# A change to a kernel

A Trainium2 kernel in raw Bass. Each change is traced through the code before it is run; then its result is given, and at the end why.

## The inputs

From the reference program:

~~~python
D_MODEL = 1024
BATCH = 1
SEQ = 256
DEPTH = 2
N_MIXERS = 2
N_HEADS = 16
HEAD_DIM = D_MODEL // N_HEADS
BLOCK_Q = 128
POOL_WINDOWS = (2, 4, 8, 16)
N_POOL_GROUPS = len(POOL_WINDOWS)
POOL_GROUP = D_MODEL // N_POOL_GROUPS
D_FF = 2816
PLE_DIM = 256
EPS = 1e-6
N_MIXERS_2 = 3
HEAD_DIM_2 = 64
N_HEADS_2 = D_MODEL // HEAD_DIM_2
D_FF_2 = 4 * D_MODEL
ROPE_THETA = 10000.0
NORM_EPS = 1e-6
NEG_INF = -1e30
NSA_KV_GROUPS = 4
NSA_CMP_LEN = 32
NSA_CMP_STRIDE = 16
NSA_CMP_HIDDEN = 4 * HEAD_DIM_2
NSA_SEL_LEN = 64
NSA_TOP_N = 16
NSA_WINDOW = 512
NSA_SEL_QBLOCK = 32
NSA_FORCE_BONUS = 1000.0
FOX_QBLOCK = 128
SWA_KV_HEADS = 2
SWA_WINDOW = 128
BAND_QBLOCK = 128
N_LAYERS_A = len(range(0, DEPTH, N_MIXERS_2))
N_LAYERS_B = len(range(1, DEPTH, N_MIXERS_2))
N_LAYERS_C = len(range(2, DEPTH, N_MIXERS_2))
_drawn_inputs = setup_inputs
def setup_inputs(seed=0):
    out = dict(first_inputs(seed))
    for name, value in second_inputs(seed + 1).items():
        if name != "x":
            out[name + "_2"] = value
    return out
def setup_inputs(seed=0):
    import zlib
    import numpy as np
    out = dict(_drawn_inputs(seed))
    spreads = {}
    factors = {'q_norm': 4.208, 'k_norm': 4.619, 'norm_ple': 5.321}
    for name, (base, spread) in spreads.items():
        noise = np.random.default_rng([zlib.crc32(name.encode()), seed]).standard_normal(out[name].shape)
        drawn = base * np.exp(spread * noise) if base else spread * noise
        out[name] = jnp.asarray(drawn.astype(out[name].dtype))
    for name, factor in factors.items():
        out[name] = (out[name] * factor).astype(out[name].dtype)
    return out
~~~

## The kernel

This version passes the check below. Parts that the changes do not touch are left out, as marked.

~~~python
from contextlib import ExitStack
import numpy as np
import concourse.bass as bass
from concourse import mybir
P = 128
TOKENS, DM = 256, 1024
TT = TOKENS // P
KC = DM // P
HEADS, DH = 16, 64
PAIRS = HEADS // 2
SLOT_HEAD = (0, 2, 1, 3)
GROUPS = 4
HG = HEADS // GROUPS
PLE = 256
D_FF, D_MLP = 2816, 4096
FFN_BLOCKS = D_FF // 256
MLP_BLOCKS = D_MLP // 256
HID = 4 * 256 + 8
HC = 2
WINDOWS = (2, 4, 8, 16)
CMP_LEN, CMP_STRIDE = 32, 16
NCMP = (TOKENS - CMP_LEN) // CMP_STRIDE + 1
NWIN = GROUPS * NCMP
CPAD = 32
# ... lines 25 to 28 left out
UNIT = 2048
RAW, RING = 3, 6
MLP_TURN, MLP_TURNS = 6, 2
FFN_U = 3 * FFN_BLOCKS
MLP_U = 2 * MLP_BLOCKS
STAGES = [
# ... lines 35 to 53 left out
QKV = 0
QT, KT = 6144, 8192
SQUARES = 4096
ACT_AT = 10240
# ... lines 58 to 71 left out
        self.sem = ctx.enter_context(nc.semaphore(name))
        self.free = free
        self.seen = {}
    def due(self, who, step=1, turn=None):
        v = self.seen.get(who, 0 if who == "pe" else self.free) + step
        self.seen[who] = v
        if turn is not None:
            v = v + turn.i * turn.each[self]
        return self.sem, v
class Turn:
    def __init__(self, i, each, units):
        self.i, self.each, self.units = i, each, units
def network_kernel(nc, stream, x_in, consts_in, cols_in, p_in, count_in, table_in, out):
    f32, f32r = mybir.dt.float32, mybir.dt.float32r
    ALU, ACT, AX = mybir.AluOpType, mybir.ActivationFunctionType, mybir.AxisListType
    stages = STAGES
    starts, units_total = [], 0
    norm_of, norms_total = [], 0
    for kind, n in stages:
# ... lines 91 to 95 left out
    with ctx:
# ... lines 97 to 99 left out
        w_hi, w_lo = sb("w_hi", RING * UNIT, f32r), sb("w_lo", RING * UNIT, f32r)
        X = sb("X", KC * TOKENS)
        hT_hi, hT_lo = sb("hT_hi", KC * TOKENS, f32r), sb("hT_lo", KC * TOKENS, f32r)
        hid_hi, hid_lo = sb("hid_hi", HID, f32r), sb("hid_lo", HID, f32r)
        arena = sb("arena", NARENA)
        sil = sb("sil", TT * 512)
# ... lines 106 to 110 left out
        ps = ctx.enter_context(nc.psum_tensor("ps", [P, 8 * 512], f32))
        def bank(b, a=0, n=512):
            return ps[:, b * 512 + a:b * 512 + a + n]
        def at(off, n):
            return arena[:, off:off + n]
        def f(ap):
            return ap.bitcast(f32)
# ... lines 118 to 126 left out
        HIDK, HIDV = at(NSA_WIN + 1024, 256), at(ACT_AT, 1024)
# ... lines 128 to 139 left out
        def chunk(t, c, n=1):
            return t[:, c * TOKENS:(c + n) * TOKENS]
# ... lines 142 to 151 left out
        def lhs(t, c, tok):
            return t[:, c * TOKENS + tok * P:c * TOKENS + (tok + 1) * P]
        def unit_cols(t, u, a, n):
            s = (u % RING) * UNIT
            return t[:, s + a:s + a + n]
        ident = K("ident")
        var, rstd = stat[:, 0:TT], stat[:, 4:4 + TT]
# ... lines 159 to 161 left out
        row_squares, half_var = stat[:, 24:28], stat[:, 28:30]
        nmax, rsum, coefs = stat[:, 80:96], stat[:, 96:112], stat[:, 112:128]
        cq = stat[:, 128:160]
        def S(name, free=0):
            return Signal(nc, ctx, name, free)
        cols_in_done, const_in, x_in_done = S("cols_in_done"), S("const_in"), [S(f"x_in_done{i}") for i in range(2)]
        row_in, out_done = S("row_in"), S("out_done")
        raw_in = [S(f"raw_in{r}") for r in range(RAW)]
        hi_done, lo_done, unit_used = S("hi_done"), S("lo_done"), S("unit_used")
        x_ready, normed, squares_ready = S("x_ready"), S("normed"), S("squares_ready")
        copied_act, copied_dve, turned = S("copied_act"), S("copied_dve"), S("turned")
        post_rstd = S("post_rstd")
        squares_added, sums_full = S("squares_added"), S("sums_full")
# ... lines 175 to 180 stand in the diff
        p_hi_done, p_ready, sg_ready = S("p_hi_done"), S("p_ready"), S("sg_ready")
        u_hi_done, pool_full, pooled = S("u_hi_done"), S("pool_full"), S("pooled")
        sq_ready, ssq_ready, rstdq_ready, qn_ready = S("sq_ready"), S("ssq_ready"), S("rstdq_ready"), S("qn_ready")
        qk_full, tr_act, tr_dve = S("qk_full"), S("tr_act"), S("tr_dve")
        z_full, z_used, l_ready, l_used, nst_raw, nst_ready = S("z_full"), S("z_used"), S("l_ready"), S("l_used"), S("nst_raw"), S("nst_ready")
        after_full, warg_ready, w_raw, w_ready = S("after_full"), S("warg_ready"), S("w_raw"), S("w_ready")
        s_full, s_used, max_ready, p_done = S("s_full"), S("s_used"), S("max_ready"), S("p_done")
        t_full, tA_done, tB_done = S("t_full"), S("tA_done"), S("tB_done")
        coef_ready, pA_ready, pB_ready = S("coef_ready"), S("pA_ready"), S("pB_ready")
        zeros_ready = S("zeros_ready")
        cos_done, rot_full, rope_done, dup_full, dup_act, dup_dve = (
            S("cos_done"), S("rot_full"), S("rope_done"), S("dup_full"), S("dup_act"), S("dup_dve"))
        gatesT_ready, hidT_full, hidcV_ready, hid_cmp = S("gatesT_ready"), S("hidT_full"), S("hidcV_ready"), S("hid_cmp")
        gates_ready, win_tmp, win_hi, win_ready = S("gates_ready"), S("win_tmp"), S("win_hi"), S("win_ready")
        hidc_ready, cmp_full, cmp_kv = S("hidc_ready"), S("cmp_full"), S("cmp_kv")
        c_taken, forget_hi, forget_split = S("c_taken"), S("forget_hi"), S("forget_split")
# ... lines 197 to 207 left out
        def _(sp):
            view = stream.rearrange("(n r) p c -> n r p c", r=RAW)
            def first(r):
# ... lines 211 to 222 left out
            for b in range(4):
                sp.wait_ge(x_ready.sem, KC * (len(stages) - 1) + 2 * b + 2)
# ... lines 225 to 227 left out
        def _(pe):
            me = "pe"
            def unit_ready(u, t=None):
                pe.wait_ge(lo_done.sem, u + 1 + (t.i * t.units if t else 0))
            def three(dst, a_hi, a_lo, b_hi, b_lo, start, stop, begun=None):
                mm = nc.tensor.matmul(dst, a_hi, b_hi, start=start, stop=False, skip_group_check=True)
                if begun:
                    mm.then_inc(begun.sem, 1)
                nc.tensor.matmul(dst, a_hi, b_lo, start=False, stop=False, skip_group_check=True)
                return nc.tensor.matmul(dst, a_lo, b_hi, start=False, stop=stop, skip_group_check=True)
            def columns(us, fresh=False, mid={}, own=None):
                per = KC // len(us)
                b0 = 2 * (blocks_done[me] % 3) if own is None else own
# ... lines 241 to 245 left out
                for k in range(KC):
# ... lines 247 to 251 left out
                    if fresh:
                        pe.wait_ge(*hT_ready.due(me))
# ... lines 254 to 259 left out
                    if k % per == per - 1:
                        mm.then_inc(unit_used.sem, 1)
# ... lines 262 to 265 left out
            def up(us, b0, tiles, full, fresh, t=None, mid={}):
                per = KC // len(us)
                for k in range(KC):
                    if k in mid:
                        mid[k]()
                    u = us[k // per]
                    if k % per == 0:
                        unit_ready(u, t)
                    if fresh:
                        pe.wait_ge(*hT_ready.due(me))
                    for m in range(tiles):
                        mm = tile3(half(b0, m), u, ((k % per) * tiles + m) * P, chunk(hT_hi, k), chunk(hT_lo, k),
                                   k == 0 and m % 2 == 0, k == KC - 1)
                        if full and (k, m) == (KC - 1, 1):
                            mm.then_inc(full.sem, 1)
                    if k % per == per - 1:
                        mm.then_inc(unit_used.sem, 1)
            def project(u):
                pe.wait_ge(*hT_ready.due(me, GROUPS))
                for k in range(KC):
                    for m in range(KC):
# ... lines 287 to 291 left out
                        if (k, m) in ((3, 3), (3, KC - 1), (KC - 1, 4), (KC - 1, KC - 1)):
                            mm.then_inc(unit_used.sem, 1)
                        elif k == KC - 1 and m % 2 == 1:
                            mm.then_inc(acc_full.sem, 1)
            def project_rows(u, k, hi, lo, mid={}):
                for b in range(4):
# ... lines 298 to 305 left out
                    if (k, b) in ((3, 1), (3, 3), (KC - 1, 3)):
                        mm.then_inc(unit_used.sem, 1)
                    elif k == KC - 1:
                        mm.then_inc(acc_full.sem, 1)
            def turn_rows():
                for hf in range(2):
                    pe.wait_ge(*copied_act.due(me))
                    pe.wait_ge(*copied_dve.due(me))
                    for c in range(4 * hf, 4 * hf + 4):
                        for tok in range(TT):
                            mm = nc.tensor.transpose(bank(4 + c // 2, c % 2 * TOKENS + tok * P, P), at(tok * DM + c * P, P), ident)
                        if c % 2 == 1:
                            mm.then_inc(turned.sem, 1)
            def spread(b):
                pe.wait_ge(*rstd_ready.due(me))
                for tok in range(TT):
                    mm = nc.tensor.matmul(bank(b, TOKENS + tok * P, P), rstd[:, tok:tok + 1].broadcast_to((P, P)), ident, start=True, stop=True, skip_group_check=True)
                mm.then_inc(rstd_full.sem, 1)
            def sums(s):
                if s:
                    pe.wait_ge(x_ready.sem, KC * s)
                else:
                    pe.wait_ge(const_in.sem, 16)
                squares_ready.due(me, 4)
                pe.wait_ge(*squares_added.due(me))
# ... lines 331 to 340 stand in the diff
                                       first and c == 0 and m % 2 == 0, last and c == HC - 1)
                    if b == 3:
                        mm.then_inc(unit_used.sem, 1)
                    elif last:
                        mm.then_inc(acc_full.sem, 1)
            def down_rows(u, h, first, last, t=None, free=None):
                unit_ready(u, t)
                pe.wait_ge(*hid_split.due(me, turn=t))
                for b in range(4):
                    if free and b == 2:
                        pe.wait_ge(*free)
                    for c in range(HC):
                        a = c * DM + b // 2 * 512
                        mm = three(out_bank(b), lhs(hid_hi, h + c, b % 2), lhs(hid_lo, h + c, b % 2), unit_cols(w_hi, u, a, 512),
                                   unit_cols(w_lo, u, a, 512), first and c == 0, last and c == HC - 1)
                    if b == 3:
                        mm.then_inc(unit_used.sem, 1)
# ... lines 358 to 377 stand in the diff
                    if k == 0:
                        unit_ready(u0 + 1)
                    pe.wait_ge(*hT_ready.due(me))
                    for j in range(2):
                        for m in range(2):
                            mm = tile3(half(j, m), u0 + j, (2 * k + m) * P, chunk(hT_hi, k), chunk(hT_lo, k), k == 0 and m == 0, k == KC - 1)
                        if k == KC - 1:
                            mm.then_inc(unit_used.sem, 1)
                sums(s)
                up([u0 + 2], 2, 2, None, False, mid={5: lambda: spread(7)})
                down_rows(u0 + 3, 0, True, False)
                u = u0 + 4
                with pe.Fori(0, MLP_TURNS) as i:
                    t = Turn(i, {hid_split: MLP_TURN}, 2 * MLP_TURN)
                    for b in range(MLP_TURN):
                        up([u + 2 * b], b % 3, 2, None, False, t)
# ... lines 394 to 400 left out
            def columns_t(us, fresh=False, mid={}):
                b0 = 2 * (blocks_done[me] % 3)
# ... lines 403 to 411 left out
            def stick(s, u0):
# ... lines 413 to 483 left out
            def softmax_attention(jobs, q_of, k_of, v_of, prologue, v_ready=None):
                heads_before = hT_ready.seen[me]
                def scores(n):
# ... lines 487 to 489 left out
                    b0 = 3 if n == 1 else 0
# ... lines 491 to 518 left out
                def weighted(n):
                    g, br = jobs[n]
                    first = n == 0 or jobs[n - 1][0] != g
                    last = n == len(jobs) - 1 or jobs[n + 1][0] != g
# ... lines 523 to 658 left out
            def nsa(s, u0):
# ... lines 660 to 691 left out
                for kv, (hi, lo) in enumerate(((hid_hi, hid_lo), (hT_hi, hT_lo))):
                    pe.wait_ge(*win_ready.due(me))
                    for jj in range(CMP_LEN // 2):
# ... lines 695 to 700 left out
                        if jj % 8 == 7:
                            mm.then_inc(unit_used.sem, 1)
# ... lines 703 to 734 left out
                pe.wait_ge(*hT_ready.due(me, GROUPS))
                for k in range(KC):
                    project_rows(u0 + 15, k, chunk(hT_hi, k), chunk(hT_lo, k))
            def pool(s, u0):
# ... lines 739 to 746 left out
                for c in range(KC):
# ... lines 748 to 755 left out
                    if c == KC - 1:
                        mm.then_inc(unit_used.sem, 1)
                    elif c % 2 == 1:
                        mm.then_inc(pool_full.sem, 1)
                ug = u0 + 5
                unit_ready(ug)
                for g in range(4):
                    pe.wait_ge(*hT_ready.due(me))
                    for m in (2 * g, 2 * g + 1):
                        for c in range(2):
                            mm = tile3(half(4, m), ug, (g * 2 + c) * 256 + (m % 2) * P, pooled_chunk(hid_hi, hT_hi, g, c), pooled_chunk(hid_lo, hT_lo, g, c),
                                       c == 0 and m % 2 == 0, c == 1)
                    mm.then_inc((acc_full if g < 3 else unit_used).sem, 1)
            def ple(s, u0):
                up([u0, u0 + 1], 0, 4, gu_full, True, mid={6: lambda: sums(s)})
# ... lines 771 to 777 stand in the diff
                                   c == 0 and m % 2 == 0, c == 1)
                    if m % 2 == 1:
                        mm.then_inc((acc_full if m < KC - 1 else unit_used).sem, 1)
            for s, ((kind, _), u0) in enumerate(zip(stages, starts)):
                {"ffn": ffn, "mlp": mlp, "stick": stick, "ple": ple, "pool": pool, "nsa": nsa, "fox": fox}[kind](s, u0)
                if kind in POST:
                    turn_rows()
        @block.scalar
        def _(act):
            me = "act"
            def split_to(n, t=None):
                n = min(n, units_total)
                while split[me] < n:
                    u = split[me]
                    split[me] += 1
                    more = t.i * t.units if t else 0
                    act.wait_ge(raw_in[u % RAW].sem, 16 * (u // RAW + 1) + (t.i * (16 * t.units // RAW) if t else 0))
                    if u >= RING:
                        act.wait_ge(unit_used.sem, u - RING + 1 + more)
                    r = u % RAW
                    nc.scalar.activation(unit_cols(w_hi, u, 0, UNIT), raw[:, r * UNIT:(r + 1) * UNIT], ACT.Copy).then_inc(hi_done.sem, 1)
            def step(ins):
                ins.then_inc(act_step.sem, 1)
                act.wait_ge(*act_step.due(me))
            def prepare(s):
                if s and stages[s - 1][0] == "ple":
                    act.wait_ge(unit_used.sem, starts[s] - 1)
                for b in range(4):
# ... lines 806 to 808 left out
                    for c in (2 * b, 2 * b + 1):
                        if s > 0:
                            act.wait_ge(*x_ready.due(me))
                        nc.scalar.activation(chunk(hT_hi, c), xs(c), ACT.Copy, scale=C("gains", s * KC + c, 1)).then_inc(hT_hi_done.sem, 1)
                    nc.scalar.activation(at(SQUARES + b * 512, 512), xs(2 * b, 2), ACT.Square).then_inc(squares_ready.sem, 1)
            def norm_rows(end):
                split_to(end + 4)
                for b in range(4):
                    if b < 3:
                        act.wait_ge(*acc_full.due(me))
                    else:
                        act.wait_ge(unit_used.sem, end)
                    nc.scalar.activation(at(SQUARES + b * 512, 512), out_bank(b), ACT.Square, accum_out=row_squares[:, b:b + 1]).then_inc(squares_ready.sem, 1)
                act.wait_ge(*post_rstd.due(me))
# ... lines 823 to 850 stand in the diff
            def mlp(s, u0):
                def one(j, used, ahead, t=None, free=None):
                    more = t.i * t.units if t else 0
                    act.wait_ge(unit_used.sem, used + more)
                    nc.scalar.activation(sil[:, 0:512], bank(j % 3), ACT.Relu).then_inc(silu_done.sem, 1)
                    split_to(ahead - 1, t)
                    act.wait_ge(*hid_ready.due(me, turn=t))
                    if free is not None:
                        act.wait_ge(unit_used.sem, free + more)
                    nc.scalar.activation(chunk(hid_hi, j % 2 * HC, HC), at(ACT_AT, 512), ACT.Copy).then_inc(hid_hi_done.sem, 1)
                    split_to(ahead, t)
                one(0, u0 + 1, u0 + 6)
                one(1, u0 + 2, u0 + 7)
                one(2, u0 + 3, u0 + 8, free=u0 + 4)
# ... lines 865 to 873 left out
            def evacuate(dst, parts=1, own=None):
# ... lines 875 to 877 left out
                nc.scalar.activation(dst, src if parts == 1 else src.rearrange("p (s d) -> p s d", s=parts), ACT.Copy, scale=rstd[:, 0:1]).then_inc(proj_free[0].sem, 1)
            def transposed_high(n):
                act.wait_ge(*hT_full.due(me))
                nc.scalar.activation(chunk(hT_hi, 2 * n, 2), bank(6 + n % 2), ACT.Copy).then_inc(hT_hi_done.sem, 1)
            def stick(s, u0):
                act.wait_ge(rstd_ready.sem, norm_of[s] + 1)
                for i in range(2):
                    for b, off in enumerate((0, DM)):
# ... lines 886 to 888 left out
                        if b == 1:
                            for half in range(2):
                                act.wait_ge(*qk_full.due(me))
                                nc.scalar.activation(at(i * DM + QT + half * 512, 512), bank(6 + half), ACT.Copy, scale=q_gain8).then_inc(tr_act.sem, 1)
                        for tok in range(TT):
                            act.wait_ge(*proj_free[tok].due(me))
                        nc.scalar.activation(at(ACT_AT, DM), at(off, DM), ACT.Square).then_inc(sq_ready.sem, 1)
# ... lines 896 to 902 left out
                def copy(n):
                    act.wait_ge(*z_full.due(me))
                    nc.scalar.activation(LOGW[n][0], ps[:, 0:1024], ACT.Copy)
                    nc.scalar.activation(LOGW[n][1], bank(2), ACT.Copy).then_inc(z_used.sem, 1)
# ... lines 907 to 938 left out
            def softmax_attention(jobs, between):
                def exponentials(n):
# ... lines 941 to 945 left out
                    for s in range(HG):
                        for qt in range(TT):
                            e = at(s0 + s * 256, 256) if qt else at(s0 + 1024 + s * P, P)
                            c, to = m0 + qt * HG + s, m0 + qt * HG + SLOT_HEAD[s]
                            ins = nc.scalar.activation(e, e, ACT.Exp, bias=nmax[:, c:c + 1], accum_out=rsum[:, to:to + 1])
                    ins.then_inc(p_done.sem, 1)
                exponentials(0)
                for n in range(len(jobs) + 1):
# ... lines 954 to 957 left out
                    if n < len(jobs):
                        act.wait_ge(*t_full.due(me))
                        w = 256 if jobs[n][1] == "cmp" else 1024
                        nc.scalar.activation(at(3072, w), ps[:, 3 * 512:3 * 512 + w], ACT.Copy).then_inc(tA_done.sem, 1)
                    if n == len(jobs) or n and jobs[n][0] != jobs[n - 1][0]:
                        transposed_high(jobs[n - 1][0])
            def fox(s, u0):
# ... lines 965 to 972 left out
                nc.scalar.activation(FORGET, MINUS_C, ACT.Copy).then_inc(forget_hi.sem, 1)
                def values(g):
                    act.wait_ge(unit_used.sem, u0 + 4 + 3 * g)
                    for tok in range(TT):
                        ins = nc.scalar.activation(at(QKV + 4096 + tok * DM + g * 256, 256), bank(4 + (3 * g + 2) % 4, tok * 256, 256), ACT.Copy, scale=rstd[:, tok:tok + 1])
                    ins.then_inc(v_taken.sem, 1)
                def exponentials():
                    act.wait_ge(*max_ready.due(me))
                    for s in range(HG):
                        for qt in range(TT):
                            e = at(s * 256, 256) if qt else at(1024 + s * P, P)
                            c, to = qt * HG + s, qt * HG + SLOT_HEAD[s]
                            ins = nc.scalar.activation(e, e, ACT.Exp, bias=nmax[:, c:c + 1], accum_out=rsum[:, to:to + 1])
                    ins.then_inc(p_done.sem, 1)
                def copy_transposed():
                    act.wait_ge(*t_full.due(me))
                    nc.scalar.activation(at(3072, 1024), ps[:, 0:1024], ACT.Copy).then_inc(tA_done.sem, 1)
                def heads_high(g):
                    if g != 1:
                        act.wait_ge(*hT_full.due(me))
                    nc.scalar.activation(heads_chunk(hid_hi, hT_hi, 2 * g, 2), HEADS_1 if g == 1 else bank(3), ACT.Copy).then_inc(hT_hi_done.sem, 1)
                def heads_aside():
                    act.wait_ge(*hT_full.due(me))
                    nc.scalar.activation(HEADS_1, bank(3), ACT.Copy).then_inc(aside_done.sem, 1)
# ... lines 997 to 1023 left out
            def nsa(s, u0):
                split_to(u0 + 9)
                for b in range(2):
# ... lines 1027 to 1029 left out
                    nc.scalar.activation(dst[DH:P, :, 0:TOKENS - 1], src[DH:P, :, 1:TOKENS], ACT.Copy).then_inc(dup_act.sem, 1)
                split_to(u0 + 13)
                act.wait_ge(*win_tmp.due(me))
                nc.scalar.activation(hid_hi[:, 0:NWIN * 16], at(NSA_WIN, NWIN * 16), ACT.Copy).then_inc(win_hi.sem, 1)
# ... lines 1034 to 1036 left out
                act.wait_ge(unit_used.sem, u0 + 11)
                act.wait_ge(*win_tmp.due(me))
                nc.scalar.activation(hT_hi[:, 0:NWIN * 16], at(NSA_WIN + NWIN * 16, NWIN * 16), ACT.Copy).then_inc(win_hi.sem, 1)
                act.wait_ge(*scaled.due(me))
# ... lines 1041 to 1043 left out
                for kv in range(2):
                    act.wait_ge(unit_used.sem, u0 + 13 + 2 * kv)
                    nc.scalar.activation(HIDC[0:NWIN, kv * CMP_HID:(kv + 1) * CMP_HID], bank(4 + kv, 0, CMP_HID)[0:NWIN], ACT.Silu).then_inc(hidc_ready.sem, 1)
# ... lines 1047 to 1049 left out
                for fc in range(2):
                    ins = nc.scalar.activation(HIDK[:, fc * P:(fc + 1) * P].rearrange("p (g c) -> p g c", g=GROUPS)[:, :, 0:NCMP],
                                               bank(6, fc * 64, NWIN).rearrange("p (g c) -> p g c", g=GROUPS), ACT.Copy)
                ins.then_inc(hid_cmp.sem, 1)
                softmax_attention(NSA_JOBS, {5: lambda: split_to(u0 + 18)})
                split_to(u0 + 21)
            def pool(s, u0):
                act.wait_ge(rstd_ready.sem, norm_of[s] + 1)
                for b in range(2):
                    b0 = 2 * (blocks_done[me] % 3)
                    blocks_done[me] += 1
                    act.wait_ge(*proj_full.due(me))
                    for tok in range(TT):
                        if b or tok:
                            act.wait_ge(unit_used.sem, u0 + 2 * b + 2)
                        nc.scalar.activation(pool_u(hid_hi, hT_hi, b, tok, 0, 512), bank(b0 + tok), ACT.Copy, scale=rstd[:, tok:tok + 1]).then_inc(u_hi_done.sem, 1)
                    if b == 0:
                        split_to(u0 + 8)
                for g in range(4):
                    act.wait_ge(*pooled.due(me))
                    nc.scalar.activation(pooled_chunk(hid_hi, hT_hi, g, 0, 2), at(2048 + g * 512, 512), ACT.Copy).then_inc(hT_hi_done.sem, 1)
                split_to(u0 + 9)
            def ple(s, u0):
                nc.scalar.preload_act_table(ACT.Sigmoid)
                for q in range(4):
                    act.wait_ge(*scaled.due(me))
                    nc.scalar.activation(at(q * 512, 512), at(q * 512, 512), ACT.Sigmoid).then_inc(sg_ready.sem, 1)
                    if q == 1:
                        split_to(u0 + 7)
            nc.scalar.preload_act_table(ACT.Silu)
            act.wait_ge(cols_in_done.sem, 16)
            nc.scalar.activation(q_gain8, C("q_gain"), ACT.Copy, scale=QSCALE).then_inc(proj_free[0].sem, 3)
            for s, ((kind, n), u0) in enumerate(zip(stages, starts)):
                if kind == "ple":
                    act.wait_ge(*row_in.due(me, 16))
                    act.wait_ge(unit_used.sem, u0 - 1)
                    nc.scalar.activation(chunk(hid_hi, 0, 2), at(9216, 512), ACT.Copy).then_inc(p_hi_done.sem, 1)
                prepare(s)
                if s == 0:
                    act.wait_ge(const_in.sem, 16)
                    nc.scalar.activation(hid_hi[:, HID - 8:HID], ident[:, 0:8], ACT.Copy)
# ... lines 1091 to 1101 left out
        def _(dve):
            me = "dve"
            def split_to(n, t=None):
                n = min(n, units_total)
                while split[me] < n:
                    u = split[me]
                    split[me] += 1
                    dve.wait_ge(hi_done.sem, u + 1 + (t.i * t.units if t else 0))
                    r = u % RAW
                    nc.vector.tensor_tensor(unit_cols(w_lo, u, 0, UNIT), raw[:, r * UNIT:(r + 1) * UNIT], f(unit_cols(w_hi, u, 0, UNIT)),
                                            ALU.subtract).then_inc(lo_done.sem, 1)
            def step(ins):
                ins.then_inc(dve_step.sem, 1)
                dve.wait_ge(*dve_step.due(me))
            def low(s, first, n=2):
                for c in range(first, first + n):
                    dve.wait_ge(*hT_hi_done.due(me))
                    nc.vector.scalar_tensor_tensor(chunk(hT_lo, c), xs(c), C("gains", s * KC + c, 1), f(chunk(hT_hi, c)), ALU.mult, ALU.subtract).then_inc(hT_ready.sem, 1)
# ... lines 1120 to 1124 left out
                nc.vector.tensor_tensor(at(SQUARES, TOKENS), at(SQUARES, TOKENS), at(SQUARES + TOKENS, TOKENS), ALU.add).then_inc(squares_added.sem, 1)
            def mean_square(b):
                dve.wait_ge(*sums_full.due(me))
                nc.vector.tensor_scalar(var, ps[:, b * 512:b * 512 + TT * P:P], 1.0 / DM, EPS, ALU.mult, ALU.add).then_inc(var_ready.sem, 1)
            def take_rstd(b):
                dve.wait_ge(*rstd_full.due(me))
                nc.vector.tensor_copy(R, bank(b, TOKENS, TOKENS)).then_inc(rstd_read.sem, 1)
                dve.wait_ge(*rstd_read.due(me))
            def by_token(n):
                return R.unsqueeze(1).broadcast_to((P, n, TOKENS))
            def chunked(ap):
                return ap.rearrange("p (c t) -> p c t", t=TOKENS)
            def times_rstd(dst, src, scale=None):
                if scale is None:
# ... lines 1139 to 1171 stand in the diff
                        one(2 + b, u + 3 * b, t)
                for sig, n in each.items():
                    sig.due(me, n * 3)
# ... lines 1175 to 1181 stand in the diff
                    dve.wait_ge(*silu_done.due(me, turn=t))
                    times_rstd(second, sil[:, 0:512]).then_inc(second_scaled.sem, 1)
                    dve.wait_ge(*second_scaled.due(me, turn=t))
                    if j:
                        dve.wait_ge(*hid_split.due(me, turn=t))
                    nc.vector.tensor_tensor(at(ACT_AT, 512), second, second, ALU.mult).then_inc(hid_ready.sem, 1)
                    split_to(ahead - 1, t)
                    dve.wait_ge(*hid_hi_done.due(me, turn=t))
                    h = j % 2 * HC
                    nc.vector.tensor_tensor(chunk(hid_lo, h, HC), at(ACT_AT, 512), f(chunk(hid_hi, h, HC)), ALU.subtract).then_inc(hid_split.sem, 1)
                    split_to(ahead, t)
                split_to(u0 + 5)
                mean_square(7)
                take_rstd(7)
                one(0, u0 + 6)
# ... lines 1197 to 1199 left out
                each = {silu_done: MLP_TURN, second_scaled: MLP_TURN, hid_hi_done: MLP_TURN, hid_split: MLP_TURN}
# ... lines 1201 to 1210 left out
            def add_to_x(s, kind, end, post):
                more = s + 1 < len(stages)
                if kind in POST:
# ... lines 1214 to 1218 left out
                    nc.vector.scalar_tensor_tensor(var, row_squares[:, 2:4], 1.0 / DM, half_var, ALU.mult, ALU.add).then_inc(var_ready.sem, 1)
                    acc_full.due(me, 3)
                    dve.wait_ge(*post_rstd.due(me))
                    for b in (1, 3):
                        nc.vector.tensor_scalar(rows_of_out(b), out_bank(b), rstd[:, 1:2], None, ALU.mult).then_inc(copied_dve.sem, 1)
                    def add(c):
                        if c % 2 == 0:
                            dve.wait_ge(*turned.due(me))
                        nc.vector.scalar_tensor_tensor(xs(c), bank(4 + c // 2, (c % 2) * TOKENS, TOKENS), C("post_gains", post * KC + c, 1), xs(c),
                                                       ALU.mult, ALU.add).then_inc(x_ready.sem, 1)
# ... lines 1229 to 1236 left out
                for b in range(4):
# ... lines 1238 to 1240 left out
                    else:
                        dve.wait_ge(unit_used.sem, end)
                    if kind == "ple":
                        dve.wait_ge(*sg_ready.due(me))
                        step(nc.vector.tensor_tensor(at(b * 512, 512), at(b * 512, 512), acc, ALU.mult))
                        ins = nc.vector.tensor_tensor(xb, xb, at(b * 512, 512), ALU.add)
                    elif kind == "ffn":
                        ins = nc.vector.scalar_tensor_tensor(xb, acc, 0.5, xb, ALU.mult, ALU.add)
                    elif kind == "stick":
                        ins = nc.vector.tensor_tensor(xb, acc, xb, ALU.add)
                    else:
                        for c in (2 * b, 2 * b + 1):
                            ins = nc.vector.scalar_tensor_tensor(xs(c), bank(4 + b, (c % 2) * TOKENS, TOKENS), C("pool_scale", c, 1), xs(c), ALU.mult, ALU.add)
                    ins.then_inc(x_ready.sem, 2)
# ... lines 1255 to 1258 left out
            def evacuate(dst, done, parts=1, own=None):
                dve.wait_ge(unit_used.sem, done)
# ... lines 1261 to 1264 left out
                nc.vector.tensor_scalar(dst, src, rstd[:, 1:2], None, ALU.mult).then_inc(proj_free[1].sem, 1)
            def evacuate_t(dsts, done, scale=None):
                b0 = 2 * (blocks_done[me] % 3)
                blocks_done[me] += 1
                dve.wait_ge(*proj_full.due(me))
                times_rstd(dsts[0], bank(b0), scale).then_inc(proj_free[0].sem, 1)
                dve.wait_ge(unit_used.sem, done)
                times_rstd(dsts[1], bank(b0 + 1), scale).then_inc(proj_free[1].sem, 1)
            def transposed_low(g):
                dve.wait_ge(*hT_hi_done.due(me))
                nc.vector.tensor_tensor(chunk(hT_lo, 2 * g, 2), bank(6 + g % 2), f(chunk(hT_hi, 2 * g, 2)), ALU.subtract).then_inc(hT_ready.sem, 1)
            def stick(s, u0):
                def keys(i):
                    for half in range(2):
                        dve.wait_ge(*qk_full.due(me))
                        nc.vector.tensor_scalar(at(i * DM + KT + half * 512, 512), bank(6 + half), C("k_gain"), None, ALU.mult).then_inc(tr_dve.sem, 1)
                mean_square(7)
                proj_full.due(me, 6)
                dve.wait_ge(rstd_ready.sem, norm_of[s] + 1)
                for i in range(2):
                    for b, off in enumerate((0, DM)):
# ... lines 1286 to 1292 left out
                        nc.vector.tensor_reduce(ssq, at(ACT_AT, DM).rearrange("p (a d) -> p a d", d=DH), AX.X, ALU.add).then_inc(ssq_ready.sem, 1)
                        split_to(u0 + 6 + 4 * i + 2 * b)
                        dve.wait_ge(*rstdq_ready.due(me))
                        nc.vector.tensor_tensor(rows, rows, rstdq.unsqueeze(2).broadcast_to((P, HEADS, DH)), ALU.mult).then_inc(qn_ready.sem, 1)
# ... lines 1297 to 1301 left out
                def stay(n):
                    dve.wait_ge(*l_ready.due(me))
                    for nst, z, l in zip(NST[n % 2], LOGW[n], LOGS):
                        ins = nc.vector.scalar_tensor_tensor(nst, z, 0.0, l, ALU.max, ALU.add)
                    ins.then_inc(nst_raw.sem, 1)
                def log_sigmoid(n):
                    dve.wait_ge(*nst_raw.due(me))
                    for z, l in zip(LOGW[n], LOGS):
                        ins = nc.vector.scalar_tensor_tensor(z, z, 0.0, l, ALU.min, ALU.subtract)
# ... lines 1311 to 1334 left out
            def softmax_attention(jobs, gates, early, spare={}):
# ... lines 1336 to 1338 left out
                def masked_scores(n):
# ... lines 1340 to 1342 left out
                    b0 = 3 if n == 1 else 0
                    if br == "cmp":
                        S = at(s0, 256)
# ... lines 1346 to 1348 left out
                        for t in range(TT):
                            ins = nc.vector.tensor_tensor(s4[:, t], c4[:, t], m3[:, t].unsqueeze(1).broadcast_to((P, HG, CPAD)), ALU.add)
# ... lines 1351 to 1359 left out
                    ins = nc.vector.tensor_tensor(sB, bank(b0 + 2).rearrange("p (h k) -> p h k", h=HG),
# ... lines 1361 to 1365 left out
                def weights(n):
# ... lines 1367 to 1374 left out
                    ins = nc.vector.tensor_tensor(c3, c3, gates[:, :, HG * g:HG * (g + 1), ("cmp", "slc", "win").index(br)], ALU.mult)
# ... lines 1376 to 1402 left out
            def fox(s, u0):
# ... lines 1404 to 1407 left out
                def masked_scores(g):
                    dve.wait_ge(*s_full.due(me))
                    for s in range(HG):
                        h = HG * g + SLOT_HEAD[s]
                        nc.vector.scalar_tensor_tensor(at(s * 256, 256), A(0, s, 0, 256), cq[:, HEADS + h:HEADS + h + 1], K("mask"), ALU.add, ALU.add)
                        ins = nc.vector.scalar_tensor_tensor(at(1024 + s * P, P), bank(2, s * P, P), cq[:, h:h + 1], K("mask", P, P), ALU.add, ALU.add)
# ... lines 1414 to 1476 left out
            def nsa(s, u0):
# ... lines 1478 to 1522 left out
                def hidden_values():
# ... lines 1524 to 1526 left out
                    for fc in range(2):
                        dst = HIDV[:, fc * 512:(fc + 1) * 512].rearrange("p (g r c) -> p g r c", g=GROUPS, r=HG)
                        for g in range(GROUPS):
                            ins = nc.vector.tensor_copy(dst[:, g, :, 0:NCMP], bank(7, fc * 64 + g * NCMP, NCMP).unsqueeze(1).broadcast_to((P, HG, NCMP)))
# ... lines 1531 to 1542 left out
            def pool(s, u0):
# ... lines 1544 to 1546 left out
                for b in range(2):
                    b0 = 2 * (blocks_done[me] % 3)
# ... lines 1549 to 1599 left out
        def _(pool):
# ... lines 1601 to 1623 left out
            def nsa():
# ... lines 1625 to 1635 left out
                def windows(kv, sig):
# ... lines 1637 to 1639 left out
                    for g in range(GROUPS):
# ... lines 1641 to 1644 left out
                        ins = nc.gpsimd.tensor_tensor(dst[:, q:half], src[:, 0:CMP_STRIDE:2, 1:NCMP + 1], pos[:, q:half], ALU.add)
# ... lines 1646 to 1729 left out
def ffn_units(gu, down):
    up = [as_units(chunks(np.concatenate([gu[:, 256 * j:256 * (j + 1)], gu[:, D_FF + 256 * j:D_FF + 256 * (j + 1)]], axis=1)))
          for j in range(FFN_BLOCKS)]
    return interleave(up, [as_units(chunks(down[256 * j:256 * (j + 1)])) for j in range(FFN_BLOCKS)])
def mlp_units(w_up, w_down):
    up = [as_units(chunks(w_up[:, 256 * j:256 * (j + 1)])) for j in range(MLP_BLOCKS)]
    down = [as_units(chunks(w_down[256 * j:256 * (j + 1)])) for j in range(MLP_BLOCKS)]
# ... lines 1737 to 1770 left out
def nsa_tables():
# ... lines 1772 to 1775 left out
    first = (i % DH < 32)[:, None]
# ... lines 1777 to 1798 left out
def kernel(**inputs):
# ... lines 1800 to 1802 left out
    units = []
# ... lines 1804 to 1844 left out
~~~

## The check

Each version is built for the chip and then run in the instruction-level simulator with its race detector on. The run must end, and the outputs must be finite and agree with the reference within bounds. A version can fail by a data race, a semaphore race, a deadlock, NaN or inf, wrong values, a read of memory that it has not written, or a refusal by the build. The simulator fills memory that was never written with NaN and refuses most reads of bytes that still belong to an earlier tile.

## Change 1, to the kernel above

~~~diff
--- before.py
+++ after.py
@@ -175,6 +175,7 @@
         var_ready, rstd_ready, rstd_full, rstd_read = S("var_ready"), S("rstd_ready"), S("rstd_full"), S("rstd_read")
         hT_full, hT_hi_done, hT_ready = S("hT_full"), S("hT_hi_done"), S("hT_ready")
         gu_full, scaled, silu_done, second_scaled = S("gu_full"), S("scaled"), S("silu_done"), S("second_scaled")
+        rows_ready, rows_turned = S("rows_ready"), S("rows_turned")
         hid_ready, hid_hi_done, hid_split = S("hid_ready"), S("hid_hi_done"), S("hid_split")
         acc_full = S("acc_full")
         proj_full, proj_free = S("proj_full"), [S("proj_free0", 3), S("proj_free1", 3)]
@@ -331,10 +332,12 @@
                 for tok in range(TT):
                     mm = nc.tensor.matmul(bank(7, tok * P, P), at(SQUARES + tok * P, P), K("ones"), start=tok == 0, stop=True, skip_group_check=True)
                 mm.then_inc(sums_full.sem, 1)
-            def down(u, h, first, last, t=None):
+            def down(u, h, first, last, t=None, mid={}):
                 unit_ready(u, t)
                 pe.wait_ge(*hid_split.due(me, turn=t))
                 for b in range(4):
+                    if b in mid:
+                        mid[b]()
                     for c in range(HC):
                         for m in (2 * b, 2 * b + 1):
                             mm = tile3(half(4, m), u, c * DM + m * P, chunk(hid_hi, h + c), chunk(hid_lo, h + c),
@@ -358,20 +361,44 @@
                     elif last:
                         mm.then_inc(acc_full.sem, 1)
             def ffn(s, u0):
-                def one(j, u, t=None, mid={}):
-                    up([u, u + 1], 2 * (j % 2), 4, gu_full, j == 0, t, mid)
+                def up_rows(us, b0, fresh, t, mid):
+                    for k in range(KC):
+                        if k in mid:
+                            mid[k]()
+                        u, a = us[k // 4], k % 4 * 512
+                        if k % 4 == 0:
+                            unit_ready(u, t)
+                        if fresh:
+                            pe.wait_ge(*hT_ready.due(me))
+                        for tok in range(TT):
+                            mm = three(bank(b0 + tok), lhs(hT_hi, k, tok), lhs(hT_lo, k, tok), unit_cols(w_hi, u, a, 512), unit_cols(w_lo, u, a, 512),
+                                       k == 0, k == KC - 1)
+                            if (k, tok) == (KC - 1, 0):
+                                mm.then_inc(gu_full.sem, 1)
+                        if k % 4 == 3:
+                            mm.then_inc(unit_used.sem, 1)
+                def turn(j, t=None):
+                    pe.wait_ge(*rows_ready.due(me, turn=t))
+                    for c in range(HC):
+                        for tok in range(TT):
+                            mm = nc.tensor.transpose(bank(2 * (j % 2), c * TOKENS + tok * P, P), at(ACT_AT + tok * 256 + c * P, P), ident)
+                    mm.then_inc(rows_turned.sem, 1)
+                def one(j, u, t=None, mid={}, in_down={}):
+                    up_rows([u, u + 1], 2 * (j % 2), j == 0, t, mid)
                     if j:
-                        down(u + 2, 0, j == 1, False, t)
+                        down(u + 2, 0, j == 1, False, t, in_down)
                 one(0, u0, mid={6: lambda: sums(s)})
-                one(1, u0 + 2, mid={2: lambda: spread(7)})
+                rstd_ready.due(me)
+                one(1, u0 + 2, mid={4: lambda: turn(0)})
                 u = u0 + 5
                 with pe.Fori(0, 4) as i:
-                    t = Turn(i, {hid_split: 2}, 6)
+                    t = Turn(i, {hid_split: 2, rows_ready: 2}, 6)
                     for b in range(2):
-                        one(2 + b, u + 3 * b, t)
+                        one(2 + b, u + 3 * b, t, {1: lambda: turn(1 + b, t)})
                 hid_split.due(me, 2 * 3)
+                rows_ready.due(me, 2 * 3)
                 u += 24
-                one(FFN_BLOCKS - 1, u)
+                one(FFN_BLOCKS - 1, u, mid={1: lambda: turn(FFN_BLOCKS - 2)}, in_down={3: lambda: turn(FFN_BLOCKS - 1)})
                 down(u + 3, HC, False, True)
             def mlp(s, u0):
                 for k in range(KC):
@@ -771,7 +798,7 @@
                 up([u0 + 2, u0 + 3], 2, 4, gu_full, False, mid={1: lambda: spread(7)})
                 unit_ready(u0 + 4)
                 pe.wait_ge(*p_ready.due(me))
-                pe.wait_ge(rstd_read.sem, norm_of[s] + 1 - sum(kind in ("stick", "pool") for kind, _ in stages[:s]))
+                pe.wait_ge(rstd_read.sem, norm_of[s] + 1 - sum(kind in ("stick", "pool", "ffn") for kind, _ in stages[:s]))
                 for m in range(KC):
                     for c in range(2):
                         mm = tile3(half(4, m), u0 + 4, c * DM + m * P, chunk(hid_hi, c), chunk(hid_lo, c),
@@ -823,28 +850,30 @@
                 for b in (0, 2):
                     nc.scalar.activation(rows_of_out(b), out_bank(b), ACT.Copy, scale=rstd[:, 0:1]).then_inc(copied_act.sem, 1)
             def ffn(s, u0):
+                act.wait_ge(rstd_ready.sem, norm_of[s] + 1)
                 def one(j, u, t=None):
                     more = t.i * t.units if t else 0
-                    act.wait_ge(*scaled.due(me, turn=t))
-                    nc.scalar.activation(sil[:, 0:512], sil[:, 0:512], ACT.Silu).then_inc(silu_done.sem, 1)
+                    b0 = 2 * (j % 2)
+                    act.wait_ge(*gu_full.due(me, turn=t))
+                    nc.scalar.activation(sil[:, 0:256], bank(b0, 0, 256), ACT.Silu, scale=rstd[:, 0:1]).then_inc(silu_done.sem, 1)
+                    act.wait_ge(unit_used.sem, u + 2 + more)
+                    nc.scalar.activation(sil[:, 256:512], bank(b0 + 1, 0, 256), ACT.Silu, scale=rstd[:, 1:2]).then_inc(silu_done.sem, 1)
                     last = j == FFN_BLOCKS - 1
                     ahead = u + 2 + RING
                     if not last and j:
                         split_to(ahead - 1, t)
-                    act.wait_ge(*hid_ready.due(me, turn=t))
-                    if j and not last:
-                        act.wait_ge(unit_used.sem, u + 3 + more)
-                    nc.scalar.activation(chunk(hid_hi, HC if last else 0, HC), at(ACT_AT, 512), ACT.Copy).then_inc(hid_hi_done.sem, 1)
+                    act.wait_ge(*rows_turned.due(me, turn=t))
+                    nc.scalar.activation(chunk(hid_hi, HC if last else 0, HC), bank(b0), ACT.Copy).then_inc(hid_hi_done.sem, 1)
                     split_to(ahead - 1 if last else ahead, t)
                 one(0, u0)
                 one(1, u0 + 2)
                 u = u0 + 5
                 with act.Fori(0, 4) as i:
-                    t = Turn(i, {scaled: 2, hid_ready: 2}, 6)
+                    t = Turn(i, {gu_full: 2, rows_turned: 2}, 6)
                     for b in range(2):
                         one(2 + b, u + 3 * b, t)
-                scaled.due(me, 2 * 3)
-                hid_ready.due(me, 2 * 3)
+                gu_full.due(me, 2 * 3)
+                rows_turned.due(me, 2 * 3)
                 split[me] += 3 * 6
                 u += 24
                 one(FFN_BLOCKS - 1, u)
@@ -1139,33 +1168,28 @@
                     return nc.vector.tensor_tensor(chunked(dst), chunked(src), by_token(2), ALU.mult)
                 return nc.vector.scalar_tensor_tensor(chunked(dst), chunked(src), scale, by_token(2), ALU.mult, ALU.mult)
             def ffn(s, u0):
-                second = at(ACT_AT + 512, 512)
                 def one(j, u, t=None):
                     b0 = 2 * (j % 2)
-                    dve.wait_ge(*gu_full.due(me, turn=t))
-                    times_rstd(sil[:, 0:512], bank(b0)).then_inc(scaled.sem, 1)
-                    dve.wait_ge(unit_used.sem, u + 2 + (t.i * t.units if t else 0))
-                    times_rstd(second, bank(b0 + 1)).then_inc(second_scaled.sem, 1)
-                    dve.wait_ge(*silu_done.due(me, turn=t))
-                    dve.wait_ge(*second_scaled.due(me, turn=t))
-                    if j:
-                        dve.wait_ge(*hid_split.due(me, turn=t))
-                    nc.vector.tensor_tensor(at(ACT_AT, 512), sil[:, 0:512], second, ALU.mult).then_inc(hid_ready.sem, 1)
+                    for tok in range(TT):
+                        dve.wait_ge(*silu_done.due(me, turn=t))
+                        ins = nc.vector.scalar_tensor_tensor(at(ACT_AT + tok * 256, 256), bank(b0 + tok, 256, 256), rstd[:, tok:tok + 1],
+                                                             sil[:, tok * 256:(tok + 1) * 256], ALU.mult, ALU.mult)
+                    ins.then_inc(rows_ready.sem, 1)
                     last = j == FFN_BLOCKS - 1
                     ahead = u + 2 + RING
                     if not last and j:
                         split_to(ahead - 1, t)
                     dve.wait_ge(*hid_hi_done.due(me, turn=t))
                     h = HC if last else 0
-                    nc.vector.tensor_tensor(chunk(hid_lo, h, HC), at(ACT_AT, 512), f(chunk(hid_hi, h, HC)), ALU.subtract).then_inc(hid_split.sem, 1)
+                    nc.vector.tensor_tensor(chunk(hid_lo, h, HC), bank(b0), f(chunk(hid_hi, h, HC)), ALU.subtract).then_inc(hid_split.sem, 1)
                     split_to(ahead - 1 if last else ahead, t)
                 mean_square(7)
                 split_to(u0 + 5)
-                take_rstd(7)
+                dve.wait_ge(rstd_ready.sem, norm_of[s] + 1)
                 one(0, u0)
                 one(1, u0 + 2)
                 u = u0 + 5
-                each = {silu_done: 2, second_scaled: 2, hid_hi_done: 2, hid_split: 2, gu_full: 2}
+                each = {silu_done: 4, hid_hi_done: 2}
                 with dve.Fori(0, 4) as i:
                     t = Turn(i, each, 6)
                     for b in range(2):
@@ -1175,7 +1199,6 @@
                 split[me] += 3 * 6
                 u += 24
                 one(FFN_BLOCKS - 1, u)
-                hid_split.due(me)
             def mlp(s, u0):
                 second = at(ACT_AT + 512, 512)
                 def one(j, ahead, t=None):
~~~

### Trace

1. The diff in order.
- New signals `rows_ready` and `rows_turned`.
- PE `down` gets `mid`.
- PE `ffn`: `up_rows` has tokens on partitions, banks b0 and b0+1. `turn` transposes arena ACT_AT into bank 2*(j%2). `spread(7)` is replaced by `rstd_ready.due(me)`. `Turn` gains `rows_ready`.
- PE `ple`: the `rstd_read` count also subtracts "ffn" stages.
- ACT `ffn`: waits on `rstd_ready`, `gu_full`, `unit_used` and `rows_turned`. It reads banks b0 and b0+1, then the turned bank. Its waits on `scaled`, `hid_ready` and `unit_used` u+3 go.
- DVE `ffn`: one `scalar_tensor_tensor` per token tile into ACT_AT, with hid_lo taken from PSUM. Its waits on `gu_full`, `second_scaled` and `hid_split` go, `each` shrinks, and `take_rstd(7)` goes.

2. Layout. The host packs 256 gate and 256 up columns per block and k. Old tiles sat at `((k % 4) * 4 + m) * P`; the new `a = k % 4 * 512` with width 512 covers the same columns. For k=0, a=0; for k=5, a=512 of unit 1; for k=7, a=1536, ending at 2048 = UNIT. Output is [tokens, gate 0..255 | up 256..511] in bank b0+tok, exactly 2 KiB. `rstd[:, tok:tok+1]` is a per-token scalar, which matches tokens on partitions. `turn` puts rows at ACT_AT + tok*256 + c*128 into column c*256 + tok*128, the `chunk` layout. The values are right.

3. Operands. DVE takes one PSUM tensor, one SBUF tensor and one [P,1] scalar, so at most one tensor comes from PSUM. `bank(b0)` minus hid_hi also has one PSUM input. The transpose takes f32 rows and `ident`, as `turn_rows` does. All are legal. The first matmul in each bank carries start over its full width, and one group uses the bank, so the written bits are clean.

4. Can ACT overwrite hid_hi while `down(j-1)` reads it, now that the u+3 wait is gone? `turn(1)` runs inside up(2) at k=1, after `down(0)` in PE order; `turn(9)` runs in up(10) after `down(8)`. The Trainium skill's TensorE page says matmuls start and complete in program order, so `rows_turned` implies the earlier down has ended. Block 10 uses chunks 2 and 3. Closed by `act.wait_ge(*rows_turned.due(me, turn=t))`.

5. Can up(j) overwrite banks still read for block j-2? up(2) writes banks 0 and 1 after `down(0)` waited on `hid_split`, which follows DVE's last read of bank 0. up(3) follows `down(1)` likewise, and up(10) follows `down(8)`. ACT_AT is rewritten for j+1 only after DVE waited `hid_hi_done` for j, which follows `rows_turned`. Closed. The lambdas are called inside the same trip, so `b` is not stale.

6. Does a cycle arise? `turn(0)` at k=4 of up(1) needs DVE rows 0, which need silu 0 twice, which need `rstd_ready` (from `sums` in up(0)) and `unit_used` u0+2. All of that precedes. In the last block, `turn(10)` at b=3 of `down(9)` needs only up(10). No cycle.

7. Counts inside the loop: `rows_ready` 2 per trip; PE due twice plus 6 makes 8 for four trips. `silu_done` rises 4 per trip and DVE has `each` 4. `gu_full` rises once per block, at (7, 0), and ACT takes 11 per stage. Within one ffn these agree.

8. `due` keeps a separate count per engine over the whole kernel: `self.seen[who]`. Who else raises `gu_full`? PE `ple` does: `up([u0, u0 + 1], 0, 4, gu_full, True, ...)` and `up([u0 + 2, u0 + 3], 2, 4, gu_full, False, ...)`, 2 increments per ple. Does ACT take those 2? ACT's `ple` is printed whole: it waits `scaled` four times and never touches `gu_full`. Before the change ACT's ffn did not either, so no book-keeping for it existed there.

9. An ffn after a ple, with one ple and n ffn stages before it: `gu_full` stands at 11n + 2, while ACT's first wait asks for 11n + 1. It passes before this stage's up(0) has finished. What else holds ACT? `rstd_ready` >= norm_of[s]+1 follows `sums(s)` at k=6 of up(0). The matmuls of k=6 and k=7 into bank 0 are still to come, and ACT reads `bank(b0, 0, 256)` without an order against them. Later blocks ask 2 too few as well. The `unit_used` wait protects only bank b0+1.

10. The other direction: DVE used to take `gu_full` 11 times per ffn through `dve.wait_ge(*gu_full.due(...))` and `each`. Now it takes none. DVE's `ple` lines are left out, but PE raises the signal twice there, and the old DVE ffn book-keeping shows DVE as its consumer. If DVE waits through `due`, then after n ffn stages the sem is at 11n or more and DVE asks for 1 and 2. `rstd_full` comes from `spread(7)` at k=1 of the second up, so banks 0 and 1 are complete by then, but banks 2 and 3 are still being written when the second wait passes. That again is a read of a PSUM bank beside PE writes.

11. Is a ffn next to a ple in `STAGES`? The list is left out. The changed ple line subtracts "ffn" stages from `stages[:s]`, which has a purpose only if some ffn precedes a ple; DEPTH is 2, so a ffn after a ple is likely too. `prepare` also handles any stage after a ple.

12. `hid_split` on DVE lags by 11 too, so the mlp wait becomes empty. In mlp, `second_scaled` is waited before the ACT_AT write and comes from a later DVE instruction than the subtraction, so that lag looks harmless. `scaled`, `hid_ready` and `second_scaled` lost their increments and their dues together.

13. Weighing. Layout, hazards inside ffn and progress close. The cross-stage count of `gu_full` does not: ACT lags by 2 after a ple, and DVE lags by 11 per ffn. The lag lowers the waits, so nothing hangs; what follows is a PSUM bank read while PE writes it, which the race detector should report first. Forecast: a data race on a PSUM bank.

Verdict before the run: it fails with a data race (chance of passing: 7 in 100).

### Result

The version failed with a data race.

~~~text
PsumBankConflict: PSUM bank conflict (core 0): DVE READ(ps) and the earlier PE WRITE(ps) both use PSUM bank 2, partitions 0-31, and nothing orders them: the earlier instruction is PE instruction #2998 and engine DVE is only synchronized with PE instructions through #2922.
Prior Instruction I-2103 :  PE Matmult out=[dt.float32@ps_set+1280:[[4096, 128], [1, 256]]] in=[dt.float32r@hT_hi_set+1792:[[2048, 128], [1, 256]], dt.float32r@w_hi_set+3712:[[12288, 128], [1, 128]]] start_tensor_calc=False stop_tensor_calc=False tile_size=(128, 128) tile_position=(0, 0) 
Current Instruction I-9539 : DVE TensorTensor wait:S[gu_full]>=2 out=[dt.float32@arena_set+1024:[[11264, 128], [1, 512]]] in=[dt.float32@ps_set+1024:[[4096, 128], [1, 512]], dt.float32@spare_set:[[512, 128], [0, 2], [1, 256]]] op=AluOpType.mult  update:S[scaled]++1
~~~

## Trying a fix

Step 10 finds it: the DVE TensorTensor waits `gu_full` >= 2, a count that ffn's 11 increments already passed, and reads bank 2 after a Matmult into it, PE being synchronized only through #2922. Step 9's ACT lag and step 12's `hid_split` lag are the same slip.

~~~diff
--- before.py
+++ after.py
@@ -176,5 +176,5 @@
         hT_full, hT_hi_done, hT_ready = S("hT_full"), S("hT_hi_done"), S("hT_ready")
         gu_full, scaled, silu_done, second_scaled = S("gu_full"), S("scaled"), S("silu_done"), S("second_scaled")
-        rows_ready, rows_turned = S("rows_ready"), S("rows_turned")
+        rows_full, rows_ready, rows_turned = S("rows_full"), S("rows_ready"), S("rows_turned")
         hid_ready, hid_hi_done, hid_split = S("hid_ready"), S("hid_hi_done"), S("hid_split")
         acc_full = S("acc_full")
@@ -375,5 +375,5 @@
                                        k == 0, k == KC - 1)
                             if (k, tok) == (KC - 1, 0):
-                                mm.then_inc(gu_full.sem, 1)
+                                mm.then_inc(rows_full.sem, 1)
                         if k % 4 == 3:
                             mm.then_inc(unit_used.sem, 1)
@@ -855,5 +855,5 @@
                     more = t.i * t.units if t else 0
                     b0 = 2 * (j % 2)
-                    act.wait_ge(*gu_full.due(me, turn=t))
+                    act.wait_ge(*rows_full.due(me, turn=t))
                     nc.scalar.activation(sil[:, 0:256], bank(b0, 0, 256), ACT.Silu, scale=rstd[:, 0:1]).then_inc(silu_done.sem, 1)
                     act.wait_ge(unit_used.sem, u + 2 + more)
@@ -870,8 +870,8 @@
                 u = u0 + 5
                 with act.Fori(0, 4) as i:
-                    t = Turn(i, {gu_full: 2, rows_turned: 2}, 6)
+                    t = Turn(i, {rows_full: 2, rows_turned: 2}, 6)
                     for b in range(2):
                         one(2 + b, u + 3 * b, t)
-                gu_full.due(me, 2 * 3)
+                rows_full.due(me, 2 * 3)
                 rows_turned.due(me, 2 * 3)
                 split[me] += 3 * 6
@@ -1200,4 +1200,5 @@
                 u += 24
                 one(FFN_BLOCKS - 1, u)
+                hid_split.due(me, FFN_BLOCKS)
             def mlp(s, u0):
                 second = at(ACT_AT + 512, 512)
~~~

With its own `rows_full`, ffn gives PE and ACT 11 counts each, and `gu_full` is left to ple, where DVE's waits for 1 and 2 match PE's increments again. `hid_split` on DVE regains its 11 per ffn. Progress is unchanged. The risks are one more semaphore and a left-out line that depends on an ffn count, such as one of `rstd_read`; later stages have also not been run. The printed counts balance, so passing is likely. Chance of passing: 85 in 100.

The patched version passed the check.

The run confirms that the patched version passes; it was not run on a chip. The patch cures the fault: `rows_full` takes `ffn` out of the count that `ple` waits on, so no order is added beyond the real one. It costs one semaphore and gives up no overlap or part of the change. `hid_split.due(me, FFN_BLOCKS)` was not tested alone, nor was the ACT side. The printed lines show no further place to mend.

## Why change 1 failed

A wait for at least a count protects only if increments that it does not count cannot fill that count early. An uncounted increment is safe when it is ordered after the wait, or after the increments that the wait counts. The 11 of `ffn` come before those of `ple`, so DVE's waits for 1 and 2 pass on them. `due` keeps one running count per engine in `self.seen[who]`, so an engine that no longer calls it falls behind the semaphore. Before the change DVE's own `gu_full` waits in `ffn` kept its count level.

A chip would be harmed: DVE may read unfinished sums. The Trainium skill's PSUM page says a TensorE write and a VectorE read on one bank and quadrant at once raise `PSUM_COLLISION`, with mostly wrong data read.

The trace in hindsight. The cause was reached, and step 10 decided it. That step inferred DVE's left-out `ple` lines from the old book-keeping, and the message confirms them. Step 11 guessed the stage order. The result fits an `ffn` before this `ple`; it does not show an `ffn` after a `ple`.

The ACT lag of step 9 is a second fault if an `ffn` follows a `ple`; its failure was not run. The patched version removes it too, since ACT waits on `rows_full`, which `ple` does not raise. The `hid_split` lag of 11 in step 12 is gone through `hid_split.due(me, FFN_BLOCKS)`. Whether that lag alone was harmless was not run.

To carry over. When a change drops a wait on a shared, ever-rising semaphore or moves it to another engine, recount each engine's expected value at every later stage that uses the semaphore, for the engine that lost the wait and any that gained it, or give the moved wait a signal of its own.
